# Attention of each binary-tree node over itself and its ancestors

A Trainium2 kernel in Tile, and a series of changes to it. Each change is traced through the code, then its result is given.

The kernel walks 48 head pairs (8 batches of 6), loading Q, K and V through `nc.gpsimd.dma_start` into bf16 staging tiles (the first pair's Q and K come through `first` instead) and transposing Q and K on the TensorEngine into PSUM. For each pair, code matmuls first write the ancestor mask (0 or a multiple of `-BIG`) into `st1` (keys 0 to 127) and `stx` (the deeper keys), score matmuls add the products of Q and K, and ScalarE applies `Exp`. The value matmuls use V with a column of ones appended, so each row sum arrives beside its output, and VectorE multiplies by the reciprocal. For heads where `wide` is true, Q is loaded with eight rows per partition, two heads share the partitions, and the Q transposes for four heads run at the even pair. `tc.manual_schedule` covers PE, DVE, Activation and Pool, and Tile supplies the semaphores.

## The reference

~~~python
import numpy as np
def setup_inputs():
    batch, heads, seq, dim = 8, 12, 512, 64
    depth = int(np.log2(seq))
    return {
        "Q": np.random.randn(batch, heads, seq, dim).astype(np.float32),
        "K": np.random.randn(batch, heads, seq, dim).astype(np.float32),
        "V": np.random.randn(batch, heads, seq, dim).astype(np.float32),
    }
def reference(Q: np.ndarray, K: np.ndarray, V: np.ndarray) -> np.ndarray:
    batch, heads, seq, dim = Q.shape
    scale = 1.0 / np.sqrt(dim)
    mask = np.zeros((seq, seq))
    for i in range(seq):
        mask[i, i] = 1
        parent = i
        while parent > 0:
            parent = (parent - 1) // 2
            mask[i, parent] = 1
    scores = np.einsum('bhqd,bhkd->bhqk', Q, K) * scale
    scores = scores + (1 - mask) * (-1e9)
    weights = np.exp(scores - np.max(scores, axis=-1, keepdims=True))
    weights = weights / (np.sum(weights, axis=-1, keepdims=True) + 1e-10)
    return np.einsum('bhqk,bhkd->bhqd', weights, V).astype(np.float32)
import numpy as _np_drawn
_drawn = setup_inputs
def setup_inputs():
    _np_drawn.random.seed(105976188)
    return _drawn()
~~~

## The kernel

This version passes the check below.

~~~python
from contextlib import ExitStack
import numpy as np
import ml_dtypes
import concourse.bass as bass
import concourse.tile as tile
from concourse import bass_utils, mybir
from concourse._compat import with_exitstack
BIG = 2.0 ** 30
KORD = ((1, 2), (1, 3), (2, 1), (0, 1), (2, 2), (2, 3), (1, 0), (2, 0),
        (3, 0), (0, 0), (3, 2), (3, 3), (1, 1), (3, 1), (0, 2), (0, 3))
K1 = 6
XW = (12, 0, 2, 10)
KCOL = {blk: 32 * (n // 2) + 288 * (n % 2) for n, blk in enumerate(KORD)}
def _meets(t, p):
    return 1 - t if t < 2 and p < 64 else t
def _tile(first):
    return [4 * (32 * r + x) + t for t, r in KORD[first:first + 4]
            for x in range(32)]
def _bits_code(nbits, key, query):
    k = np.zeros((2 * nbits, len(key)))
    q = np.zeros((2 * nbits, len(query)))
    for i in range(nbits):
        for v in range(2):
            for r, x in enumerate(key):
                k[2 * i + v, r] = x is not None and (x >> i) & 1 == v
            for c, x in enumerate(query):
                q[2 * i + v, c] = x is None or (x >> i) & 1 != v
    return k, q
def _path_code(nbits, key, query):
    def path(n):
        m = n + 1
        return [int(x) for x in bin(m)[3:]]
    k = np.zeros((2 * nbits, len(key)))
    q = np.zeros((2 * nbits, len(query)))
    for i in range(nbits):
        for v in range(2):
            for r, n in enumerate(key):
                a = path(n)
                k[2 * i + v, r] = i < len(a) and a[i] == v
            for c, n in enumerate(query):
                a = path(n)
                q[2 * i + v, c] = not (i < len(a) and a[i] == v)
    return k, q
def _codes(S, P):
    anc = np.zeros((S, S), dtype=bool)
    for i in range(S):
        anc[i, i] = True
        q = i
        while q > 0:
            q = (q - 1) // 2
            anc[i, q] = True
    key1 = _tile(K1)
    qry1 = [4 * p + t for t in range(4) for p in range(P)]
    k1, q1 = _path_code(7, key1, qry1)
    cols, keys, low, high = [], [], [], []
    for t in range(4):
        for p in range(32, P):
            n = 4 * p + t
            kx = _tile(XW[_meets(t, p)])
            cols.append(n)
            keys.append(kx)
            for half, to in ((range(64), low), (range(64, P), high)):
                see = [r for r in half if anc[n, kx[r]]]
                assert len(see) <= 1
                to.append(see[0] % 64 if see else None)
    ka, qa = _bits_code(6, [r if r < 64 else None for r in range(P)], low)
    kb, qb = _bits_code(6, [r - 64 if r >= 64 else None for r in range(P)], high)
    kx_, qx = np.concatenate([ka, kb]), np.concatenate([qa, qb])
    seen = np.zeros((S, S), dtype=int)
    ok = k1.T @ q1 == 0
    for c, n in enumerate(qry1):
        for r in range(P):
            seen[n, key1[r]] += ok[r, c]
    ok = kx_.T @ qx == 0
    for c, n in enumerate(cols):
        for r in range(P):
            if ok[r, c]:
                seen[n, keys[c][r]] += 1
    assert (seen == anc).all()
    def rows(a):
        z = np.zeros((32, a.shape[1]))
        z[0:len(a)] = a
        return z
    return np.concatenate(
        [rows(k1), rows(-BIG * q1), rows(kx_), rows(-BIG * qx)], axis=1
    )
@with_exitstack
def kernel_body(
    ctx: ExitStack,
    tc: tile.TileContext,
    Q: bass.AP,
    K: bass.AP,
    V: bass.AP,
    out: bass.AP,
):
    nc = tc.nc
    B, H, S, D = Q.shape
    P = nc.NUM_PARTITIONS
    assert (S, D) == (512, 64) and H % 2 == 0
    T = 4
    HP = H // 2
    VW = D + 2
    scale = float(1.0 / np.sqrt(D))
    fp32 = mybir.dt.float32
    bf16 = mybir.dt.bfloat16
    AF = mybir.ActivationFunctionType
    ALU = mybir.AluOpType
    PSUM = bass.MemoryType.PSUM
    kput = []
    for t in range(T):
        o = sorted(range(T), key=lambda r: KCOL[t, r])
        at = [KCOL[t, r] for r in o]
        assert at[3] - at[2] == at[1] - at[0]
        kput.append((o, at))
    eye = np.eye(P)
    mats = [eye] + [
        np.concatenate([eye[:, 32 * r:32 * r + 32] for r in o], axis=1)
        for o, _ in kput
    ]
    perm_np = np.concatenate(mats, axis=1).astype(ml_dtypes.bfloat16)
    code_np = _codes(S, P).astype(ml_dtypes.bfloat16)
    perm_dram = nc.inline_tensor(perm_np, name="tree_perms")
    code_dram = nc.inline_tensor(code_np, name="tree_codes")
    consts = ctx.enter_context(tc.tile_pool(name="consts", bufs=1))
    first = consts.tile([P, 2, 2, T * D], fp32)
    for eng, src, x in ((nc.sync, K, 0), (nc.scalar, Q, 1)):
        eng.dma_start(
            out=first[:, x, :, :],
            in_=src[0, 0:2].rearrange("h (p t) d -> p h (t d)", t=T),
        )
    ptile = consts.tile([P, perm_np.shape[1]], bf16)
    nc.sync.dma_start(out=ptile[:, :], in_=perm_dram.ap())
    ctile = consts.tile([P, code_np.shape[1]], bf16)
    nc.vector.memset(ctile[:, :], 0.0)
    for p in (0, 64):
        nc.sync.dma_start(out=ctile[p:p + 32, :], in_=code_dram.ap())
    perms = [ptile[:, P * i:P * i + P] for i in range(len(mats))]
    ck1, cq1, ckx, cqx = (
        ctile[:, x:x + n]
        for x, n in ((0, 128), (128, 512), (640, 128), (768, 384))
    )
    NS = 4
    AHEAD = 12
    FIRST = (16, 18, 20, 22, 24)
    LATE = 10
    NV = 3
    NX = 3
    fix = ctx.enter_context(tc.tile_pool(name="fix", bufs=1))
    v1s = [fix.tile([P, H, VW], bf16, name=f"v1_{i}") for i in range(NV)]
    vxs = [fix.tile([P, H, T, VW], bf16, name=f"vx_{i}") for i in range(NV)]
    etxs = [fix.tile([P, 2, T, P], bf16, name=f"etx_{i}") for i in range(NX)]
    for i in range(NX):
        nc.vector.memset(etxs[i][:, :, :, 0:32], 0.0)
    for i in range(NV):
        nc.vector.memset(v1s[i][:, :, D:VW], 1.0)
        nc.vector.memset(vxs[i][:, :, :, D:VW], 1.0)
    stage = ctx.enter_context(tc.tile_pool(name="stage", bufs=NS))
    work = ctx.enter_context(tc.tile_pool(name="work", bufs=4))
    et1pool = ctx.enter_context(tc.tile_pool(name="et1pool", bufs=3))
    opool = ctx.enter_context(tc.tile_pool(name="opool", bufs=12))
    psumS = ctx.enter_context(tc.tile_pool(name="psumS", bufs=1, space=PSUM))
    psumT = ctx.enter_context(tc.tile_pool(name="psumT", bufs=1, space=PSUM))
    psumO = ctx.enter_context(tc.tile_pool(name="psumO", bufs=1, space=PSUM))
    tqs = psumT.tile([P, 2, 512], bf16)
    pairs = [(b, hp) for b in range(B) for hp in range(HP)]
    N = len(pairs)
    plan = [(0, V, 0, 0, 6), (0, Q, 0, 2, 6), (0, K, 0, 2, 6),
            (0, Q, 0, 6, 8), (0, K, 0, 6, 8), (0, V, 0, 6, H), (0, Q, 0, 8, H),
            (0, K, 0, 8, H), (0, Q, 1, 0, 4), (0, K, 1, 0, 4),
            (0, V, 1, 0, 6), (0, Q, 1, 4, 8), (0, K, 1, 4, 8), (0, V, 1, 6, H),
            (0, Q, 1, 8, H), (0, K, 1, 8, H), (0, V, 2, 0, H)]
    for b in range(2, B):
        at = HP * b - 2
        if b < 3:
            for x in range(3):
                plan += [(at + 2 * x, Q, b, 4 * x, 4 * x + 4),
                         (at + 2 * x, K, b, 4 * x, 4 * x + 4)]
        elif b < B - 1:
            plan += [(at, Q, b, 0, 8), (at, K, b, 0, 6)]
        else:
            plan += [(at, Q, b, 0, 4), (at, K, b, 0, 6), (at + 2, Q, b, 4, 8)]
        if b < B - 1:
            plan.append((at + 3, V, b + 1, 0, H))
        if b >= 3:
            plan += [(at + 3, K, b, 6, 8), (at + 4, Q, b, 8, H)]
            if b < B - 1:
                plan[-2:] = [(at + 3, Q, b, 8, H), (at + 3, K, b, 6, H)]
            else:
                plan += [(at + 4, K, b, 8, 10), (at + 5, K, b, 10, H)]
    plan.reverse()
    loaded, issued, jobs, at_pair = {}, [], [], [0]
    def wide(b, h):
        return b >= 3
    def head(i, hi):
        b, hp = pairs[i]
        if wide(b, 2 * hp):
            return 4 * (hp // 2) + 2 * hi + hp % 2
        return 2 * hp + hi
    def load(upto, most=None):
        while plan and (plan[-1][0] <= upto if most is None else len(issued) < most):
            _, src, b, h0, h1 = plan.pop()
            kind = "q" if src is Q else "k" if src is K else "v"
            if (kind, b) not in loaded:
                loaded[kind, b] = stage.tile([P, H, T * D], bf16, name=kind + "s")
            to = loaded[kind, b][:, h0:h1, :]
            if kind == "q" and wide(b, h0):
                assert all(wide(b, h) for h in range(h0, h1))
                first_row = src[b, h0]
                nc.gpsimd.dma_start(
                    out=to.rearrange("p (x a) d -> p x (a d)", a=2),
                    in_=bass.AP(
                        first_row.tensor, first_row.offset,
                        [[2 * T * D, P], [2 * S * D, (h1 - h0) // 2], [1, 2 * T * D]],
                    ),
                )
            else:
                assert kind != "q" or not any(wide(b, h) for h in range(h0, h1))
                nc.gpsimd.dma_start(
                    out=to, in_=src[b, h0:h1].rearrange("h (p t) d -> p h (t d)", t=T)
                )
            issued.append((kind, b))
            if kind == "v":
                small = spread(b, h0, h1)[1]
                jobs.append((len(issued) + (6 if b == 0 and h0 == 0 else 8), b, small))
            if jobs and jobs[0][0] <= len(issued):
                _, nb, small = jobs[0]
                assert nb < NV or at_pair[0] >= HP * (nb - NV + 1)
                n = 4 if nb < 2 else 2
                copies(small[:n], nc.gpsimd.tensor_copy)
                del small[:n]
                if not small:
                    jobs.pop(0)
    def pick(v, t0, t1):
        stop = t1 + (1 if t1 > t0 else -1)
        return v[:, :, t0:stop if stop >= 0 else None:t1 - t0, :]
    def spread(b, h0, h1):
        vs = loaded["v", b]
        v1, vx = v1s[b % NV], vxs[b % NV]
        v = vs[:, h0:h1, :].rearrange("p h (t d) -> p h t d", t=T)
        big = [
            (vx[64:P, h0:h1, 0:3:2, 0:D], v[64:P, :, 0:3:2, :]),
            (vx[0:64, h0:h1, 1:4:2, 0:D], v[64:P, :, 1:4:2, :]),
        ]
        for part, c, t0, t1 in ((0, 0, 1, 2), (32, 0, 3, 0), (64, 1, 2, 1),
                                (96, 1, 0, 3)):
            assert KORD[XW[c] + part // 32] == (t0, 1)
            assert KORD[XW[c + 2] + part // 32] == (t1, 1)
            big.append((
                vx[part:part + 32, h0:h1, c:c + 3:2, 0:D],
                pick(v[32:64], t0, t1),
            ))
        small = [
            (v1[32 * r:32 * r + 32, h0:h1, 0:D], v[0:32, :, KORD[K1 + r][0], :])
            for r in range(T)
        ]
        return big, small
    def copies(ops, eng=None):
        for o, i in ops:
            (eng or nc.vector.tensor_copy)(out=o, in_=i)
    state, ready, done, stored = {}, {}, {}, []
    def transposes(i):
        b, hp = pairs[i]
        qs, ks = loaded["q", b], loaded["k", b]
        group = wide(b, 2 * hp)
        tk = psumT.tile([P, 576], bf16)
        def put(o, src, t, mat):
            for hi in range(2):
                nc.tensor.matmul(
                    out=o[D * hi:D * hi + D], rhs=perms[mat],
                    lhsT=src[:, head(i, hi), D * t:D * t + D],
                    start=True, stop=True, is_transpose=True,
                )
        if not group:
            for t in range(T):
                put(tqs[:, i % 2, P * t:P * t + P], qs, t, 0)
        elif i % 2 == 0:
            q8 = qs[:, 2 * hp:2 * hp + 4, :].rearrange("p (x a) d -> p x (a d)", a=2)
            for t in range(2 * T):
                at = P * (t % T) + P // 2 * (t // T)
                for hi in range(2):
                    nc.tensor.matmul(
                        out=tqs[D * hi:D * hi + D, :, at:at + P // 2],
                        rhs=perms[0].rearrange("k (j p) -> k j p", j=2),
                        lhsT=q8[:, hi, D * t:D * t + D],
                        start=True, stop=True, is_transpose=True,
                    )
        for t in range(T):
            at = kput[t][1]
            if at[1] - at[0] == 32:
                step, run = at[2] - at[0], 64
            else:
                step, run = at[1] - at[0], 32
                assert at[2] - at[1] == step
            o = tk[:, at[0]:]
            o = bass.AP(o.tensor, o.offset, [list(o.ap[0]), [step, P // run], [1, run]])
            put(o, ks, t, 1 + t)
        if not group:
            qt = work.tile([P, 512], bf16)
            nc.vector.tensor_copy(out=qt[:, :], in_=tqs[:, i % 2, :])
        elif i % 2 == 0:
            qt2 = work.tile([P, 2, 512], bf16)
            nc.vector.tensor_copy(
                out=qt2[:, :, :].rearrange("d j (t p u) -> d (j t) u p", t=T, u=2),
                in_=tqs[:, :, :].rearrange("d j (t u p) -> d (j t) u p", t=T, u=2),
            )
            ready[i], ready[i + 1] = qt2[:, 0, :], qt2[:, 1, :]
        if group:
            qt = ready.pop(i)
        kt = work.tile([P, 512], bf16)
        nc.scalar.copy(
            out=kt[:, :].rearrange("d (i j x) -> d i j x", j=2, x=32),
            in_=tk[:, :].rearrange("d (j i x) -> d i j x", j=2, x=32)[:, 0:8],
        )
        state[i] = (qt, kt)
    def used(a):
        return a.rearrange("d (t p) -> d t p", t=T)[:, :, 32:P]
    def meeting(a, c):
        if c == 0:
            return a[:, 64:192]
        if c == 1:
            return a[:, 0:384].rearrange("d (n x) -> d n x", n=2)[:, :, 0:64]
        return a[:, P * c + 32:P * c + P]
    def scores(i):
        b, hp = pairs[i]
        q_, k_ = state[i]
        st1 = psumS.tile([P, 2, 512], fp32)
        stx = psumS.tile([P, 2, 512], fp32)
        def mm(dst, lhsT, rhs, first):
            nc.tensor.matmul(
                out=dst, lhsT=lhsT, rhs=rhs, start=first, stop=True,
                skip_group_check=not first,
            )
        hb = [slice(D * hi, D * hi + D) for hi in range(2)]
        q = [q_[hb[hi], :] for hi in range(2)]
        k = [k_[hb[hi], :] for hi in range(2)]
        for hi in range(2):
            mm(st1[:, hi, :], ck1[hb[hi], :], cq1[hb[hi], :], True)
        for hi in range(2):
            key = k[hi][:, 32 * K1:32 * K1 + P]
            mm(st1[:, hi, :], key, q[hi], False)
        et1 = et1pool.tile([P, 2, 512], bf16)
        nc.scalar.activation(
            out=et1[:, :, :], in_=st1[:, :, :], func=AF.Exp, scale=scale
        )
        for hi in range(2):
            mm(used(stx[:, hi, :]), ckx[hb[hi], :], cqx[hb[hi], :], True)
        for c in range(T):
            for hi in range(2):
                key = k[hi][:, 32 * XW[c]:32 * XW[c] + P]
                to = stx[:, hi, :]
                mm(meeting(to, c), key, meeting(q[hi], c), False)
        etx = etxs[i % NX]
        nc.scalar.activation(
            out=etx[:, :, :, 32:P],
            in_=stx[:, :, :].rearrange("p h (t q) -> p h t q", t=T)[:, :, :, 32:P],
            func=AF.Exp, scale=scale,
        )
        state[i] = (et1, etx)
    def values(i):
        b, hp = pairs[i]
        v1, vx = v1s[b % NV], vxs[b % NV]
        et1, etx = (
            e[:, :, :] if len(e.shape) == 3 else e[:, :, :, :].rearrange(
                "p h t q -> p h (t q)")
            for e in state.pop(i)
        )
        last = i == N - 1
        if last:
            o2 = psumS.tile([P, 2, 512], fp32, name="st1")
        else:
            o2 = psumO.tile([P, 2, 512], fp32)
        full, part = [], []
        for hi in range(2):
            h = head(i, hi)
            full += [(hi, 0, P, t, et1, v1[:, h, 0:D + 1]) for t in range(T)]
        for hi in range(2):
            h = head(i, hi)
            full += [(hi, 0, P, t, etx, vx[:, h, t, 0:D + 1]) for t in (2, 3)]
            for c in range(2):
                v = vx[:, h, c, 0:D + 1]
                part += [(hi, 0, 64, 1 - c, etx, v), (hi, 64, P, c, etx, v)]
        mms = full + part
        if last:
            mms.sort(key=lambda m: m[0])
        for n, (hi, p0, p1, t, e, v) in enumerate(mms):
            nc.tensor.matmul(
                out=o2[p0:p1, hi, (D + 1) * t:(D + 1) * (t + 1)],
                lhsT=e[:, hi, P * t + p0:P * t + p1], rhs=v,
                start=hi not in (m[0] for m in mms[:n]),
                stop=hi not in (m[0] for m in mms[n + 1:]),
                skip_group_check=True,
            )
        if i % 2 == 0:
            done[i // 2] = opool.tile([P, 4, T * D], fp32, name="of")
        of = done[i // 2][:, places(i, 0, 2), :]
        o4 = o2[:, :, 0:T * (D + 1)].rearrange("p h (t x) -> p h t x", t=T)
        of4 = of.rearrange("p h (t d) -> p h t d", t=T)
        rec = work.tile([P, 2, T, 1], fp32)
        for h0, h1 in ((0, 1), (1, 2)) if last else ((0, 2),):
            nc.vector.reciprocal(
                out=rec[:, h0:h1, :, :], in_=o4[:, h0:h1, :, D:D + 1]
            )
            nc.vector.tensor_tensor(
                out=of4[:, h0:h1, :, :], in0=o4[:, h0:h1, :, 0:D],
                in1=rec[:, h0:h1, :, :].to_broadcast([P, h1 - h0, T, D]),
                op=ALU.mult,
            )
            if last:
                store((nc.sync, nc.scalar)[h0], i, h0, h1)
    def places(i, h0, h1):
        x = [head(i, hi) % 4 for hi in range(h0, h1)]
        return slice(x[0], x[-1] + 1, x[1] - x[0] if len(x) > 1 else 1)
    def store(eng, i, h0=None, h1=None):
        b, hp = pairs[i]
        at = slice(0, 4) if h0 is None else places(i, h0, h1)
        h = 4 * (hp // 2)
        eng.dma_start(
            out=out[b, h:h + 4].rearrange("h (p t) d -> p h (t d)", t=T)[:, at, :],
            in_=done[i // 2][:, at, :],
        )
        stored.append(i)
    E = mybir.EngineType
    with tc.manual_schedule(engines={E.PE, E.DVE, E.Activation, E.Pool}):
        deal = {}
        for i in range(N):
            b, hp = pairs[i]
            if i < 9:
                nb, h0, h1 = ((0, 6, H), (1, 0, 6), (1, 6, H))[i // 3]
                deal[i] = (nb, h0, h1, 2 * (i % 3), 2 * (i % 3) + 2)
            elif i < 12:
                deal[i] = (2, 0, H, 2 * (i % 3), 2 * (i % 3) + 2)
            elif b + 1 < B:
                deal[i] = (b + 1, 0, H, hp, hp + 1)
        warm = psumO.tile([P, 2, 512], fp32, name="o2")
        def keep_warm(n):
            for x in range(n):
                nc.tensor.matmul(
                    out=warm[:, x % 2, :], lhsT=perms[0], rhs=ptile[:, 0:512],
                    start=True, stop=True,
                )
        loaded["k", 0] = stage.tile([P, H, T * D], bf16, name="ks")
        load(0, 14)
        nc.scalar.copy(out=loaded["k", 0][:, 0:2, :], in_=first[:, 0, :, :])
        nc.vector.tensor_copy(out=loaded["q", 0][:, 0:2, :], in_=first[:, 1, :, :])
        keep_warm(3)
        transposes(0)
        scores(0)
        keep_warm(3)
        big = spread(0, 0, 6)[0]
        copies(big[:4])
        transposes(1)
        copies(big[4:])
        for i in range(N):
            at_pair[0] = i
            load(i + AHEAD, FIRST[i] if i < len(FIRST) else None)
            upto = i - LATE if i + AHEAD < N - 1 else i - 1
            while 2 * len(stored) + 1 <= min(upto, N - 3):
                store(nc.gpsimd, 2 * len(stored))
            if i < 2:
                values(i)
            if i == 0:
                scores(1)
            if i + 2 < N:
                transposes(i + 2)
            if 0 < i < N - 1:
                scores(i + 1)
            if i >= 2:
                values(i)
            if i == N - 2:
                store(nc.gpsimd, i, 0, 2)
            if i in deal:
                b, h0, h1, n0, n1 = deal[i]
                copies(spread(b, h0, h1)[0][n0:n1])
        assert not plan and not jobs
_INS = ['Q', 'K', 'V']
_OUTS = [((8, 12, 512, 64), 'float32')]
def kernel(**inputs):
    import numpy as _np
    import concourse.bacc as _bacc
    import concourse.tile as _tile
    from concourse import mybir as _mybir
    from concourse.bass_utils import run_bass_kernel_spmd as _run
    nc = _bacc.Bacc("TRN2", target_bir_lowering=False, num_devices=1)
    arrays, args = {}, []
    for name in _INS:
        a = _np.ascontiguousarray(inputs[name])
        if a.dtype.kind in "iu":
            a = a.astype(_np.int64)
        arrays[f"in_{name}_dram"] = a
        args.append(nc.dram_tensor(f"in_{name}_dram", a.shape, _mybir.dt.from_np(a.dtype), kind="ExternalInput").ap())
    for i, (shape, dtype) in enumerate(_OUTS):
        dt = _mybir.dt.from_np(_np.dtype(dtype))
        args.append(nc.dram_tensor(f"out_{i}_dram", shape, dt, kind="ExternalOutput").ap())
    with _tile.TileContext(nc) as tc:
        kernel_body(tc, *args)
    r = _run(nc, [arrays], core_ids=[0])
    got = tuple(r.results[0][f"out_{i}_dram"] for i in range(len(_OUTS)))
    return got[0]
~~~

## The check

Each version is built for the chip and then run in the instruction-level simulator with its race detector on. The run must end, and the outputs must be finite and agree with the reference within bounds. A version can fail by a data race (a PSUM bank conflict among them), a semaphore race, a deadlock, NaN or inf, wrong values, a read of memory that it has not written, or a refusal by the build. The simulator fills memory that was never written with NaN and refuses most reads of bytes that still belong to an earlier tile. Tile gives a tile its slot at its first write; tiles of one tag take their slots in the order in which the code first writes them, while other ready work may be reordered; a deadlock over slots is found when the kernel is built.

## Change 1, to the kernel above

~~~diff
--- before.py
+++ after.py
@@ -299,10 +299,7 @@
             nc.vector.tensor_copy(out=qt[:, :], in_=tqs[:, i % 2, :])
         elif i % 2 == 0:
             qt2 = work.tile([P, 2, 512], bf16)
-            nc.vector.tensor_copy(
-                out=qt2[:, :, :].rearrange("d j (t p u) -> d (j t) u p", t=T, u=2),
-                in_=tqs[:, :, :].rearrange("d j (t u p) -> d (j t) u p", t=T, u=2),
-            )
+            nc.vector.tensor_copy(out=qt2[:, :, :], in_=tqs[:, :, :])
             ready[i], ready[i + 1] = qt2[:, 0, :], qt2[:, 1, :]
         if group:
             qt = ready.pop(i)
~~~

For grouped pairs, the copy from `tqs` into `qt2` no longer reorders columns from `(t u p)` to `(t p u)` and now copies straight through. Two things are to be checked: whether the column order that `qt2` hands to `scores` is the query order of `cq1`, `cqx` and `meeting`, and whether `qt2[:, 0, :]` and `qt2[:, 1, :]` each hold the query heads that `head` names for their pair.

A wide Q load gives each partition `2 * T * D` = 512 contiguous elements for every two heads, which is eight rows, so one head fills 64 partitions. The grouped loop places sub-row `t` of partition x at column `at` + x, with `at = P * (t % T) + P // 2 * (t // T)`. Writing t as 4u + r, that column holds row 8x + t = 4(2x + u) + r, so `tqs` runs in (r, u, x) order. `cq1` is built from `qry1`, whose column 128r + p is row 4p + r, with p = 2x + u. `cqx` and `meeting` use the same order. After the straight copy, column 5 of block 3 belongs to query 23 but holds x = 5, u = 0, which is row 43. Only p = 0 and p = 127 keep their places.

The head assignment holds. Half j of `tqs` takes partitions 64j to 64j + 63, so `qt2[:, j, :]` holds head 4g + 2hi + j of group g, the head that `head` names.

`values` writes column 128r + p as row 4p + r. From batch 3 on, nearly every row gets another query's scores under its own mask, so the values are wrong.

Verdict: it gives wrong values.

Result: the version gave wrong values.

~~~text
output 0 (8, 12, 512, 64): relative error 7.441e-01 (under 2e-2 is asked for); farthest at (7, 8, 23, 56): -1.2128984928131104 for 2.659392833709717
~~~

## Change 2, to the kernel above

This one passes the check and is taken as given; later changes start from it.

~~~diff
--- before.py
+++ after.py
@@ -299,10 +299,7 @@
             nc.vector.tensor_copy(out=qt[:, :], in_=tqs[:, i % 2, :])
         elif i % 2 == 0:
             qt2 = work.tile([P, 2, 512], bf16)
-            nc.vector.tensor_copy(
-                out=qt2[:, :, :].rearrange("d j (t p u) -> d (j t) u p", t=T, u=2),
-                in_=tqs[:, :, :].rearrange("d j (t u p) -> d (j t) u p", t=T, u=2),
-            )
+            nc.vector.tensor_copy(out=qt2[:, :, :], in_=tqs[:, :, :])
             ready[i], ready[i + 1] = qt2[:, 0, :], qt2[:, 1, :]
         if group:
             qt = ready.pop(i)
@@ -320,6 +317,23 @@
         if c == 1:
             return a[:, 0:384].rearrange("d (n x) -> d n x", n=2)[:, :, 0:64]
         return a[:, P * c + 32:P * c + P]
+    def split(a, c):
+        if c is None:
+            return a.rearrange("d (t x u) -> d t x u", t=T, u=2)
+        m = meeting(a, c)
+        if c == 0:
+            return m.rearrange("d (n x u) -> d n x u", n=2, u=2)
+        if c == 1:
+            return m.rearrange("d n (x u) -> d n x u", u=2)
+        return m.rearrange("d (x u) -> d x u", u=2)
+    def paired(a, c):
+        at, dims = (
+            (0, [[P, T], [1, 64]]) if c is None else
+            (32, [[96, 2], [1, 32]]) if c == 0 else
+            (0, [[160, 2], [1, 32]]) if c == 1 else
+            (P * c + 16, [[1, 48]])
+        )
+        return bass.AP(a.tensor, a.offset + at, [list(a.ap[0])] + dims + [[64, 2]])
     def scores(i):
         b, hp = pairs[i]
         q_, k_ = state[i]
@@ -337,7 +351,10 @@
             mm(st1[:, hi, :], ck1[hb[hi], :], cq1[hb[hi], :], True)
         for hi in range(2):
             key = k[hi][:, 32 * K1:32 * K1 + P]
-            mm(st1[:, hi, :], key, q[hi], False)
+            if wide(b, 2 * hp):
+                mm(split(st1[:, hi, :], None), key, paired(q[hi], None), False)
+            else:
+                mm(st1[:, hi, :], key, q[hi], False)
         et1 = et1pool.tile([P, 2, 512], bf16)
         nc.scalar.activation(
             out=et1[:, :, :], in_=st1[:, :, :], func=AF.Exp, scale=scale
@@ -348,7 +365,10 @@
             for hi in range(2):
                 key = k[hi][:, 32 * XW[c]:32 * XW[c] + P]
                 to = stx[:, hi, :]
-                mm(meeting(to, c), key, meeting(q[hi], c), False)
+                if wide(b, 2 * hp):
+                    mm(split(to, c), key, paired(q[hi], c), False)
+                else:
+                    mm(meeting(to, c), key, meeting(q[hi], c), False)
         etx = etxs[i % NX]
         nc.scalar.activation(
             out=etx[:, :, :, 32:P],
~~~

## Change 3, on top of change 2

~~~diff
--- before.py
+++ after.py
@@ -190,7 +190,7 @@
     plan.reverse()
     loaded, issued, jobs, at_pair = {}, [], [], [0]
     def wide(b, h):
-        return b >= 3
+        return (b, h // 4) not in ((0, 0), (0, 1), (1, 1))
     def head(i, hi):
         b, hp = pairs[i]
         if wide(b, 2 * hp):
@@ -299,7 +299,10 @@
             nc.vector.tensor_copy(out=qt[:, :], in_=tqs[:, i % 2, :])
         elif i % 2 == 0:
             qt2 = work.tile([P, 2, 512], bf16)
-            nc.vector.tensor_copy(out=qt2[:, :, :], in_=tqs[:, :, :])
+            nc.vector.tensor_copy(
+                out=qt2[:, :, :].rearrange("d j (t p u) -> d (j t) u p", t=T, u=2),
+                in_=tqs[:, :, :].rearrange("d j (t u p) -> d (j t) u p", t=T, u=2),
+            )
             ready[i], ready[i + 1] = qt2[:, 0, :], qt2[:, 1, :]
         if group:
             qt = ready.pop(i)
@@ -365,10 +368,7 @@
             for hi in range(2):
                 key = k[hi][:, 32 * XW[c]:32 * XW[c] + P]
                 to = stx[:, hi, :]
-                if wide(b, 2 * hp):
-                    mm(split(to, c), key, paired(q[hi], c), False)
-                else:
-                    mm(meeting(to, c), key, meeting(q[hi], c), False)
+                mm(meeting(to, c), key, meeting(q[hi], c), False)
         etx = etxs[i % NX]
         nc.scalar.activation(
             out=etx[:, :, :, 32:P],
~~~

The change widens `wide` to all but three groups, restores the reordering copy into `qt2`, and returns the `stx` matmuls to `meeting` while the `st1` matmuls keep `paired`. Two things are to be checked: whether every Q load in `plan` falls wholly inside or outside `wide`, and whether the `st1` and `stx` matmuls both read `qt2` in the column order that its copy writes.

`plan` loads batch 0's Q as 2:6, 6:8 and 8:12, and only the last is wide. Batch 1 has 0:4 wide, 4:8 not, 8:12 wide. All Q loads from batch 2 on are wide throughout, and heads 0 and 1 of batch 0 arrive plain through `first`. Every load keeps to one side.

The copy now writes `qt2` in `(t p u)` order, so column 128t + p holds query 4p + t. For `stx`, `meeting(q[hi], c)` and `meeting(to, c)` take the same columns of that order, so those products are right. For `st1`, a grouped pair still uses `paired(q[hi], None)`, whose steps are 128 for t, 1 for x and 64 for u. Its position (t, x, u) lands on `split` column 128t + 2x + u but reads `qt2` column 128t + 64u + x.

Take query 70: t = 2, p = 17, so x = 8 and u = 1. It reads column 72 of block 2, which holds query 290. Keys 0 to 127 are thus scored with the wrong query under query 70's mask, and query 70 has no other keys. Its output row is wrong.

Verdict: it gives wrong values.

Result: the version gave wrong values.

~~~text
output 0 (8, 12, 512, 64): relative error 8.230e-01 (under 2e-2 is asked for); farthest at (7, 2, 70, 23): 2.9405033588409424 for -0.7409480810165405
~~~

## Change 4, on top of change 2

~~~diff
--- before.py
+++ after.py
@@ -190,7 +190,7 @@
     plan.reverse()
     loaded, issued, jobs, at_pair = {}, [], [], [0]
     def wide(b, h):
-        return b >= 3
+        return (b, h // 4) not in ((0, 0), (0, 1), (1, 1))
     def head(i, hi):
         b, hp = pairs[i]
         if wide(b, 2 * hp):
@@ -351,10 +351,7 @@
             mm(st1[:, hi, :], ck1[hb[hi], :], cq1[hb[hi], :], True)
         for hi in range(2):
             key = k[hi][:, 32 * K1:32 * K1 + P]
-            if wide(b, 2 * hp):
-                mm(split(st1[:, hi, :], None), key, paired(q[hi], None), False)
-            else:
-                mm(st1[:, hi, :], key, q[hi], False)
+            mm(st1[:, hi, :], key, q[hi], False)
         et1 = et1pool.tile([P, 2, 512], bf16)
         nc.scalar.activation(
             out=et1[:, :, :], in_=st1[:, :, :], func=AF.Exp, scale=scale
~~~

The change widens `wide` to all but three groups and makes the `st1` matmul read `q[hi]` directly, while the straight copy into `qt2` and `paired` for `stx` stay. Two things are to be checked: whether the query order in `st1` for grouped pairs agrees with `cq1` and the value matmuls, and whether each Q load in `plan` and the `first` copy suit the new `wide`.

The straight copy leaves `qt2` as the grouped transposes wrote `tqs`: column 128t + 64u + x holds row 4(2x + u) + t. `cq1` follows `qry1`, where column 128t + p is row 4p + t. The changed line `mm(st1[:, hi, :], key, q[hi], False)` pairs column with column, so it adds scores in (t, u, x) order onto a mask in (t, p) order. Query 23 is t = 3, p = 5. That column of `qt2` has u = 0 and x = 5, so it holds row 43. The value matmuls take `e[:, hi, P * t + p0:P * t + p1]` and put column 128t + p on partition p, slot t, so row 43's scores on keys 0 to 127 are delivered as row 23. `stx` is still read through `paired` and stays right, but it covers only the deeper keys.

The loads suit the new `wide`. Batch 0's Q loads are 2:6, 6:8 (not wide) and 8:12 (wide), batch 1's are 0:4 wide, 4:8 not and 8:12 wide, and later ones are all wide. `first` fills heads 0 and 1 of batch 0, which are not wide.

The top of the tree is mis-scored in every grouped pair, so the values are wrong.

Verdict: it gives wrong values.

Result: the version gave wrong values.

~~~text
output 0 (8, 12, 512, 64): relative error 8.223e-01 (under 2e-2 is asked for); farthest at (7, 8, 23, 56): -1.2128984928131104 for 2.659392833709717
~~~

## Change 5, on top of change 2

~~~diff
--- before.py
+++ after.py
@@ -299,7 +299,10 @@
             nc.vector.tensor_copy(out=qt[:, :], in_=tqs[:, i % 2, :])
         elif i % 2 == 0:
             qt2 = work.tile([P, 2, 512], bf16)
-            nc.vector.tensor_copy(out=qt2[:, :, :], in_=tqs[:, :, :])
+            nc.vector.tensor_copy(
+                out=qt2[:, :, :].rearrange("d j (t p u) -> d (j t) u p", t=T, u=2),
+                in_=tqs[:, :, :].rearrange("d j (t u p) -> d (j t) u p", t=T, u=2),
+            )
             ready[i], ready[i + 1] = qt2[:, 0, :], qt2[:, 1, :]
         if group:
             qt = ready.pop(i)
@@ -351,10 +354,7 @@
             mm(st1[:, hi, :], ck1[hb[hi], :], cq1[hb[hi], :], True)
         for hi in range(2):
             key = k[hi][:, 32 * K1:32 * K1 + P]
-            if wide(b, 2 * hp):
-                mm(split(st1[:, hi, :], None), key, paired(q[hi], None), False)
-            else:
-                mm(st1[:, hi, :], key, q[hi], False)
+            mm(st1[:, hi, :], key, q[hi], False)
         et1 = et1pool.tile([P, 2, 512], bf16)
         nc.scalar.activation(
             out=et1[:, :, :], in_=st1[:, :, :], func=AF.Exp, scale=scale
@@ -365,10 +365,7 @@
             for hi in range(2):
                 key = k[hi][:, 32 * XW[c]:32 * XW[c] + P]
                 to = stx[:, hi, :]
-                if wide(b, 2 * hp):
-                    mm(split(to, c), key, paired(q[hi], c), False)
-                else:
-                    mm(meeting(to, c), key, meeting(q[hi], c), False)
+                mm(meeting(to, c), key, meeting(q[hi], c), False)
         etx = etxs[i % NX]
         nc.scalar.activation(
             out=etx[:, :, :, 32:P],
~~~

The change restores the reordering copy from `tqs` into `qt2` and makes all score matmuls read `q[hi]` directly or through `meeting`, leaving `split` and `paired` uncalled. Two things are to be checked: whether the copy's `(t u p)` to `(t p u)` mapping gives `qt2` the query order of `cq1` and `cqx`, and whether every consumer of `qt2` in `scores` reads that order.

The grouped transposes put sub-row 4u + t of partition x at `tqs` column 128t + 64u + x, and that entry is row 8x + 4u + t = 4(2x + u) + t. The copy reads its source as `(t u p)` and writes its destination as `(t p u)`, so the entry moves to column 128t + 2x + u. With p = 2x + u this is column 128t + p for row 4p + t, which is the order of `qry1` behind `cq1`. Query 23 (t = 3, p = 5, so x = 2, u = 1) moves from offset 66 of block 3 to offset 5. `cqx` lists p from 32 to 127 in each block, and `used` selects just those columns of `stx`.

`scores` has two kinds of reader. The `st1` matmul takes all 512 columns of `q[hi]` against all 512 of `st1`. The `stx` matmuls apply `meeting` with the same `c` to the query and to the destination, so each column meets its own. Neither goes through `paired` or `split`, so the reordering happens exactly once. Pairs outside `wide` get `qt` from `tqs` already in (t, p) order, and the same two lines serve them.

Verdict: it passes the check.

Result: the version passed the check.
